# A change to a kernel

A Trainium2 kernel in raw Bass. Each change is traced through the code before it is run; then its result is given, and at the end why.

## The inputs

From the reference program:

~~~python
D_MODEL = 1024
BATCH = 1
SEQ = 1024
DEPTH = 1
DEC_BATCH = 8
DEC_SEQ = 1
PAST_LEN = 1024
PAGE_SIZE = 128
HEAD_DIM = 64
A_HEADS = 8
A_KV_HEADS = 4
A_GROUP = A_HEADS // A_KV_HEADS
D_ATTN = A_HEADS * HEAD_DIM
IDX_HEADS = 8
IDX_DIM = 64
TOPK_MAX = 256
Q_BLOCK = 128
N_BUCKETS = 32
MAX_DISTANCE = 128
H_HEADS = 8
H_KEY = 64
H_VAL = 64
D_HKEY = H_HEADS * H_KEY
D_HGRN = H_HEADS * H_VAL
HG_CHUNK = 64
D_MIX = D_ATTN + D_HGRN
EPS = 1e-6
SPLIT_WIDTHS = (D_ATTN, A_KV_HEADS * HEAD_DIM, A_KV_HEADS * HEAD_DIM, D_ATTN,
                IDX_HEADS * IDX_DIM, IDX_HEADS, IDX_DIM,
                D_HKEY, D_HKEY, D_HGRN, D_HGRN)
D_IN = sum(SPLIT_WIDTHS)
kernel_name = 'hymba_dsa_hgrn2_step'
F32 = jnp.float32
_drawn_inputs = setup_inputs
def setup_inputs(seed: int = 0) -> dict:
    key = jax.random.key(seed)
    ks = jax.random.split(key, 16)
    n_pages = PAST_LEN // PAGE_SIZE
    n_pool = (DEC_BATCH * n_pages * 5) // 4
    nrm = jax.random.normal
    page_table = jax.random.permutation(ks[0], n_pool)[:DEC_BATCH * n_pages]
    page_table = page_table.reshape(DEC_BATCH, n_pages).astype(jnp.int32)
    return {
        'x_prompt': nrm(ks[1], (BATCH, SEQ, D_MODEL), F32),
        'x_sample': nrm(ks[2], (DEC_BATCH, DEC_SEQ, D_MODEL), F32),
        'cache_k': nrm(ks[3], (DEPTH, n_pool, PAGE_SIZE, A_KV_HEADS, HEAD_DIM), F32),
        'cache_v': nrm(ks[4], (DEPTH, n_pool, PAGE_SIZE, A_KV_HEADS, HEAD_DIM), F32),
        'cache_ik': nrm(ks[5], (DEPTH, n_pool, PAGE_SIZE, IDX_DIM), F32),
        'state_hgrn': 0.5 * nrm(ks[6], (DEPTH, DEC_BATCH, H_HEADS, H_KEY, H_VAL), F32),
        'page_table': page_table,
        'rel_bias': 0.5 * nrm(ks[7], (N_BUCKETS, A_HEADS), F32),
        'ln_g': 1.0 + 0.1 * nrm(ks[8], (DEPTH, D_MODEL), F32),
        'w_in': nrm(ks[9], (DEPTH, D_MODEL, D_IN), F32) * D_MODEL ** -0.5,
        'q_norm_g': 1.0 + 0.1 * nrm(ks[10], (DEPTH, HEAD_DIM), F32),
        'k_norm_g': 1.0 + 0.1 * nrm(ks[11], (DEPTH, HEAD_DIM), F32),
        'hgrn_lb': nrm(ks[12], (DEPTH + 1, D_HKEY), F32),
        'hgrn_norm_g': 1.0 + 0.1 * nrm(ks[13], (DEPTH, H_VAL), F32),
        'w_out': nrm(ks[14], (DEPTH, D_MIX, D_MODEL), F32) * D_MIX ** -0.5,
    }
def setup_inputs(seed=0):
    import zlib
    import numpy as np
    out = dict(_drawn_inputs(seed))
    spreads = {}
    factors = {'rel_bias': 3.125, 'q_norm_g': 8.0}
    for name, (base, spread) in spreads.items():
        noise = np.random.default_rng([zlib.crc32(name.encode()), seed]).standard_normal(out[name].shape)
        drawn = base * np.exp(spread * noise) if base else spread * noise
        out[name] = __import__('jax').numpy.asarray(drawn.astype(out[name].dtype))
    for name, factor in factors.items():
        out[name] = (out[name] * factor).astype(out[name].dtype)
    return out
~~~

## The kernel

This version passes the check below. Parts that the changes do not touch are left out, as marked.

~~~python
import numpy as np
import concourse.bass as bass
from concourse import mybir
from contextlib import ExitStack
F32 = mybir.dt.float32
F32R = mybir.dt.float32r
BF16 = mybir.dt.bfloat16
F16 = mybir.dt.float16
I32 = mybir.dt.int32
ACT = mybir.ActivationFunctionType
ALU = mybir.AluOpType
AX = mybir.AxisListType
P = 128
D = 1024
KC = D // P
T = 1024
NT = T // P
SB = 8
TT = T + SB
# ... lines 20 to 25 left out
SUB = 32
# ... lines 27 to 31 left out
UW = 256
# ... lines 33 to 41 left out
def rows(i):
    return P if i < NT else SB
CHUNKS = [(0, 384), (384, 384), (768, 264)]
UNITS = [("ix", 0), ("iq", 0), ("iq", 1), ("gh", 0), ("hg", 0), ("hv", 0), ("hv", 1),
# ... lines 46 to 49 left out
NUO = D // UW
UIX = UNITS.index(("ix", 0))
XW = IH + HD
# ... lines 53 to 59 left out
MIX_AT = [35, 37, 39, 42, 45, 48, 53, 59]
MIX_ROWS_AT = [33, 33, 38, 41, 44, 47, 52, 57]
OUT_AT = [41, 43, 45, 47, 49, 51, 52, 54, 55, 58, 62]
# ... lines 63 to 70 stand in the diff
        return [(x, "T", b, c) for x, b, c in FRONT]
    if u == 1 or u == NU - 1:
        return []
# ... lines 74 to 82 left out
    return [(u, "N", i, 0) for i in range(NT + 1)]
JOB0 = [0]
for _u in range(NU + NUO):
# ... lines 86 to 97 stand in the diff
QUERIES_AT = JOB0[LAST] + 15
ROWS_AT = JOB0[LAST - 2]
BUILD_AT = {JOB0[LAST] + q: i for q, i in ((4, 0), (6, 1), (8, 2), (10, 3), (12, 4), (14, 5), (16, 6), (17, 7))}
BANK = [n % 4 if n < JOB0[LAST] else (n - JOB0[LAST]) % 2 for n in range(JOB0[NU])]
PREV = [max([m for m in range(n) if BANK[m] == BANK[n]], default=-1) for n in range(JOB0[NU])]
# ... lines 103 to 112 left out
CHUNK0 = [JOB0[u + 2] + 4 for u in HGU]
# ... lines 114 to 122 left out
def hymba_step(nc, x_prompt, x_sample, w_main, w_ix, cache_kt, cache_v, cache_ikt, state, pages,
# ... lines 124 to 126 left out
    with ExitStack() as ctx:
        cur = [16512]
# ... lines 129 to 132 left out
        def sb(name, shape, dt=F32):
            off = cur[0]
            cur[0] += (size(shape, dt) + 31) // 32 * 32
            assert cur[0] <= 229344, (name, cur[0])
            return at(name, shape, dt, off)
        def over(start, *parts):
            out = []
            for name, shape, dt in parts:
                out.append(at(name, shape, dt, start))
                start += (size(shape, dt) + 31) // 32 * 32
            out.append(start)
            return out
        def sem(name):
            return ctx.enter_context(nc.semaphore(name))
        def ge(eng, s, v):
            if v > 0:
                eng.wait_ge(s, v)
        IDN = sb("ident", [P])
# ... lines 151 to 155 left out
        STAT = sb("x_stats", [4, NT + 1])
        LG = sb("ln_gain", [KC])
# ... lines 158 to 174 left out
        SQK = sb("qk_square_sums", [3, NT + 1, 12])
        SHO = sb("ho_square_sums", [3, NT, 8])
        DE = sb("chunk_decay", [2, NT])
# ... lines 178 to 198 left out
        XR0 = cur[0]
        XH = sb("xT_high", [KC, TT], F32R)
        XL = sb("xT_low", [KC, TT], F32R)
        QS, KA, KB, _ = over(XR0, ("qT_stack", [AH, TT], F32R), ("kT_high", [KVH, TT], F32R),
                             ("kT_low", [KVH, TT], F32R))
        WR = sb("w_raw", [2, 4, UW])
        W0 = cur[0]
        VP = [over(W0 + o, (f"page_values_{x}", [NPG, UW], F32))[0]
              for x, o in enumerate((-8192, 0, 16384, 8192, 24576))]
        WH = sb("w_high", [2, KC, UW], F32R)
        WL = sb("w_low", [2, KC, UW], F32R)
        S0T, VBT, QHP, _e = over(W0 + 8192, ("state_in", [SB, NG, HD], F32), ("v_spread", [SB, NG, HD], F32),
                                 ("hq_padded", [SB * NG, BR], F32))
        assert _e <= cur[0]
        S0 = cur[0]
        SC = sb("scores", [SCW])
        SCS = sb("scores_sample", [PAST + 32])
        R0_ = cur[0]
        RB = sb("relu", [2, T])
        XB, _e = over(S0, ("x_rows", [6, D], F32))
        assert _e <= cur[0]
        MSK, = over(S0, ("mask", [SCW], BF16))[:1]
        HOR, HGR, HOSM, _e = over(S0 + SCW * 2, ("ho_in", [2, 512], F32), ("hgate_in", [2, 512], F32),
                                  ("ho_sample", [HD], F32))
        assert _e <= S0 + SCW * 4
        QR, KR, _ = over(S0 + SCW * 2, ("q_rows", [2, 512], F32), ("k_rows", [2, KVH, 2, HD], F32))
        SQ, _ = over(S0 + SCW * 2, ("square", [512], F32))
        XRS, YST, _ = over(S0 + SCW * 4, ("x_res", [2, UW], F32), ("y_rows", [2, UW], F32))
        MSKS, _e = over(S0 + SCW * 4, ("mask_sample", [PAST + 16], BF16))
        assert _e <= R0_, (_e, R0_)
        PTP, _e = over(S0 + SCW * 4, ("prob_T", [NPG, BR], F32))
        assert _e <= R0_, (_e, R0_)
        FB, QB, _ = over(R0_, ("decay_log", [T], F32), ("hq", [T], F32))
        PSM, _ = over(cur[0], ("prob_sample", [PAST + 4], F32))
        JK0 = cur[0]
        JK = sb("flag", [PAST + 8], F16)
        CU = sb("flag_count", [PAST + 8], F16)
        QRS, KRS, _e = over(JK0, ("q_rows_sample", [512], F32), ("k_rows_sample", [KVH, 2, HD], F32))
        assert _e <= cur[0]
        IKT2, _ = over(S0 + SCW * 4, ("index_keys_T2", [PAST], F32))
        JA, _ = over(JK0, ("square_junk", [D], BF16))
        AGR, _ = over(JK0, ("agate_in", [2, 512], F32))
        I0 = cur[0]
# ... lines 242 to 247 stand in the diff
        HV, HK, QI, ATB, HO, _e = over(I0, ("hv", [NT + 1, 512], F32), ("hk", [T], F32), ("q_decayed", [T], F32),
                               ("intra", [2, 2, P], F32), ("ho_rows", [NT, P], F32))
        QD, _ = over(_e - NT * P * 4, ("q_decayed_ref", [T], F32))
        assert _e <= cur[0], (_e, cur[0])
        OSM, _ = over(I0, ("out_by_head", [SB, UW], F32))
        AO, PB, _e = over(I0, ("attn_out", [NT + 1, 512], F32), ("prob", [3, T], F32))
        KP = [over(o, (f"page_keys_{x}", [2, 512], F32))[0]
              for x, o in enumerate((W0 - 8192, W0 - 4096, W0, W0 + 4096, S0 + SCW * 2, S0 + SCW * 2 + 4096))]
        QPD, JKS, CUS, _ = over(I0, ("q_padded", [2, SB, 32], F32), ("flag_sample", [PAST + 8], F16),
                                ("flag_count_sample", [PAST + 8], F16))
        assert _e <= cur[0]
        TRF, ANT, _ = over(cur[0], ("causal_add_f", [P], F32), ("antidiagonal", [P], F32))
# ... lines 260 to 266 stand in the diff
        KT = sb("k_ref", [NT * SUB * 10])
        KTN = sb("k_rows_h", [2, P])
        INM = sb("intra_mask", [2, P])
        ST_OFF = cur[0]
# ... lines 271 to 273 left out
        IXT, IKN, _e = over(H0, ("ix_T", [TT], F32), ("ik_rows", [NT + 1, HD], F32))
        IKT, _e = over(_e, ("index_keys_T", [3, PAST], F32))
        assert _e <= H0 + 8192 + 10240 + 1024
        IQP, _ = over(ST_OFF + 2048, ("iq_padded", [4, BR], F32))
        RSM, _e = over(H0, ("relu_sample", [PAST + 1], F32))
        BRAW, = over(R0_, ("bias_raw", [AH, NEAR], F32))[:1]
        BL, = over(R0_, ("bias_low", [AH, NEAR], F32R))[:1]
        VT, BH, PT0, PT1, _e = over(H0, ("values_T", [NT, UW], F32), ("bias_high", [AH, NEAR], F32R),
                                    ("pT_0", [NT, P], F32), ("pT_1", [NT, P], F32))
        assert _e <= cur[0], (_e, cur[0])
        PTS = [PT0, PT1, PT2]
        PSA = ctx.enter_context(nc.psum_tensor("psum", [P, 8 * 512], F32))
        def ps(bank, n=512, r=P, r0=0, o=0):
            return PSA[r0:r, bank * 512 + o:bank * 512 + o + n]
        d_q = nc.dram_tensor("q_spill", [TT, 512], F32).ap()
        d_k = nc.dram_tensor("k_spill", [TT, UW], F32).ap()
# ... lines 290 to 309 left out
        OH, REL, _ = over(ST_OFF, ("bucket_of_distance", [UL], F32), ("rel_bias", [AH], F32))
        def row0(i):
            return min(i, NT) * P
# ... lines 313 to 347 left out
        def inverse_root(eng, link, out, x, tmp, done=None):
            link(eng.tensor_scalar(out.bitcast(I32), x.bitcast(I32), -0.5, 1597463007.0, ALU.mult, ALU.add))
            for n in range(3):
                link(eng.tensor_tensor(tmp, out, out, ALU.mult))
                link(eng.tensor_tensor(tmp, tmp, x, ALU.mult))
                link(eng.tensor_scalar(tmp, tmp, -0.5, 1.5, ALU.mult, ALU.add))
                last = eng.tensor_tensor(out, out, tmp, ALU.mult)
                if n < 2 or done is None:
# ... lines 356 to 368 stand in the diff
            ref = b4[:, :, SUB // 2 - 1]
            for x in range(4):
# ... lines 371 to 394 left out
            last.then_inc(s["k_decayed_ready"], 1)
        def split_half(gp, u, h):
# ... lines 397 to 403 stand in the diff
            for h in range(2):
                split_half(gp, u, h)
        def load_rows(sp, i):
# ... lines 407 to 415 left out
            sp.dma_start(KR[:, sl, :, 0, :], d_k[row0(i):row0(i) + P, :].rearrange("t (h d) -> t h d", d=HD))\
                .then_inc(s[f"qk_rows_in{sl}"], 16)
            sp.dma_start(QR[:, sl, :], d_q[row0(i):row0(i) + P, :]).then_inc(s[f"qk_rows_in{sl}"], 16)
# ... lines 419 to 428 left out
        def load_key_pages(eng, numbers, n):
            first, x = n // SB * 4, n % 6
            if n < 2:
                eng.wait_ge(s["weights_low_ready"], 2 * NU)
            elif n < 4:
                eng.wait_ge(s["job_done"], JOB0[NU])
# ... lines 435 to 571 left out
        def gp_tail(gp, link, numbers):
            def roots(t):
                x, out, tmp = (t[:, k, :, :].rearrange("p i h -> p (i h)") for k in (0, 1, 2))
# ... lines 575 to 654 left out
        def act_query_tile(act, i):
# ... lines 656 to 658 left out
            act.activation(QS[HD:P, 1:AH:2, c], hi, ACT.Copy).then_inc(s["q_high_ready"], 1)
        def act_sample_queries(act):
            act.wait_ge(s["sample_q_transposed"], 1)
            act.wait_ge(s["sample_q_cleared"], 1)
            for kv2 in range(2):
                for g in range(2):
                    dst = bass.AP(QPD, kv2 * HD * 512 + 2 * kv2 + g, [[512, HD], [256 + 4, 2], [4 * 32, 2], [32 + 8, 4]])
                    src = ps(6, 32, (g + 1) * HD, g * HD)\
# ... lines 667 to 669 left out
        def act_bias(act):
            act.wait_ge(s["bias_in"], 16)
            act.wait_ge(s["intra_products_ready"], NT * NG)
            act.activation(BH[:, :, :], BRAW[:, :, :], ACT.Copy).then_inc(s["bias_high_ready"], 1)
        def mix_high(act, x):
            i = ORDER[x]
            for h in (1, 0):
                if h == 0 and i < NT:
                    act.wait_ge(s["mix_gated"], x + 1 - (x > ORDER.index(NT)))
                    src = AO[:, i, :]
                else:
                    act.wait_ge(s["mix_transposed"], 2 * x + h + 1)
                    src = ps(5 + h)
                src = src.rearrange("p (k t) -> p k t", t=P)[:, :, 0:rows(i)]
                act.activation(XH[:, 4 * h:4 * h + 4, row0(i):row0(i) + rows(i)], src, ACT.Copy)\
                    .then_inc(s["mix_high_ready"], 1)
        def act_tail(act, link, high_w):
            def sample(kind, b):
                if kind == "hgrn":
                    act.wait_ge(s["sample_hgrn_ready"], 1)
                    act.activation(ps(6, HD, BR, o=320), ps(6, HD, BR, o=256), ACT.Square, accum_out=MN[0:BR, 0:1])
                    act.activation(HOSM[0:BR, :], ps(6, HD, BR, o=256), ACT.Copy).then_inc(s["sample_hgrn_copied"], 1)
# ... lines 692 to 789 left out
        def dve_rows(dve, link, chain):
            dve.wait_ge(s["job_copied"], JOB0[UNITS.index(("q", 1)) + 1])
            x, out, tmp = (SQK[:, k, :, :].rearrange("p i h -> p (i h)") for k in (0, 1, 2))
# ... lines 793 to 808 left out
        def dve_tail(dve, link):
# ... lines 810 to 822 left out
            def mix_low(x):
                i = ORDER[x]
                c = slice(row0(i), row0(i) + rows(i))
                for n, h in enumerate((1, 0)):
                    dve.wait_ge(s["mix_high_ready"], 2 * x + n + 1)
                    src = AO[:, i, :] if h == 0 and i < NT else ps(5 + h)
                    src = src.rearrange("p (k t) -> p k t", t=P)[:, :, 0:rows(i)]
# ... lines 830 to 945 left out
        def pe_build(pe, i):
            pe.wait_ge(s["qk_normed"], i + 1)
            if i == 0:
                pe.wait_ge(s["job_copied"], JOB0[LAST])
# ... lines 950 to 963 left out
        def pe_tail(pe):
            def scores(m):
                t, h = tile(m), m % AH
                w = P * (t + 1)
                if m == 0:
                    pe.wait_ge(s["job_copied"], JOB0[NU])
# ... lines 970 to 1013 left out
            def mix(x):
# ... lines 1015 to 1020 left out
                for h in range(2):
                    ge(pe, s["mix_low_ready"], 2 * x)
                    for k in range(4):
                        rows_ = HOR[0:r, x % 2, :] if h else AO[0:r, i, :] if i == NT else AGR[0:r, x % 2, :]
                        src = rows_[:, k * P:(k + 1) * P]
                        last = pe.transpose(ps(5 + h, r, o=k * P), src, IDN[0:r, 0:r])
                    last.then_inc(s["mix_transposed"], 1)
            def out(y):
                v, x = OUTS[y]
                sl, i = (NU + v) % 2, ORDER[x]
                if x == 0:
                    pe.wait_ge(s["weights_low_ready"], 2 * (NU + v) + 2)
# ... lines 1033 to 1042 left out
            def sample(kind, b):
# ... lines 1044 to 1097 left out
                elif kind == "values":
                    pair, half = b // 2, b % 2
                    if half == 0:
                        for x in (2 * pair, 2 * pair + 1):
                            pe.wait_ge(s[f"pages_in{x % 6}"], KEY_PAGES[x % 6] + 128 * (x // 6 + 1))
                        ge(pe, s["sample_out_copied"], pair)
# ... lines 1104 to 1106 left out
                    out_ = [ps(6, UW, 32 * x + AH, 32 * x, pair % 2 * UW) for x in range(2)]
# ... lines 1108 to 1141 left out
        def _(sp):
            def load_x(g):
                for i in range(3 * g, 3 * g + 3):
                    sp.dma_start(x_buf(i)[0:rows(i)], x_rows(i)).then_inc(s[f"x_in{i}"], 16)
            load_x(0)
# ... lines 1147 to 1155 stand in the diff
            for dst, src in ((PT_[0:1, :], pages), (LBR[:, :, :], lbs), (BITF[:, :], c_bits),
                             (QG[:, :], q_g), (KG[:, :], k_g), (HNG[:, :], hn_g),
                             (E8[0:8, :], c_e8[0]), (E8H[0:8, :], c_e8[1]), (OH[0:32, :], c_oh), (REL[0:32, :], rel),
                             (INM[:, :, :], c_masks[:, 0:256]),
                             (HM[0:BR, :], c_masks[0:BR, 656:674]), (TRF[:, :], c_masks[:, 400:528]), (ANT[:, :], c_masks[:, 528:656])):
                sp.dma_start(dst, src).then_inc(s["const_in"], 16)
            load_weights(sp, 2)
            load_weights(sp, 3)
# ... lines 1164 to 1169 left out
            load_weights(sp, 4)
            staged = 0
            for u in range(3, NU):
                kind, a = UNITS[u]
                late = LATE if (u == 3 or u - 2 in HGU) and u < LAST else -1
                if u + 2 < NU and late < 0:
                    load_weights(sp, u + 2)
# ... lines 1177 to 1179 left out
                for q, (v, form, i, c) in enumerate(jobs(u)):
                    n = JOB0[u] + q
                    kind, a = UNITS[v]
                    if q == late and u + 2 < NU:
                        load_weights(sp, u + 2)
# ... lines 1185 to 1189 left out
                    if kind in STAGED:
                        ge(sp, s["job_copied"], n + 1)
# ... lines 1192 to 1195 left out
                        else:
                            dst = dst[row0(i):row0(i) + rows(i), a * UW:(a + 1) * UW]
                        sp.dma_start(dst, STG[0:rows(i), staged % 4, :]).then_inc(s[f"rows_out{staged % 4}"], 16)
                        staged += 1
                if kind == "hv":
                    ge(sp, s["job_copied"], JOB0[u + 1])
                    for hh in range(2):
                        src = HV[0:SB, NT, a * UW:(a + 1) * UW].rearrange("b (j h v) -> b h j v", h=2, v=HD)
                        sp.dma_start(d_hv.ap()[hh, :, 2 * a:2 * a + 2, :], src[:, hh]).then_inc(s["hv_out"], 16)
                if u - 3 in HGU[:NG - 1]:
                    j = HGU.index(u - 3)
                    ge(sp, s["chunk_output_copied"], NT * (j + 1))
# ... lines 1208 to 1211 left out
        def _(gp):
            chain = [0]
            def link(ins):
                chain[0] += 1
                ins.then_inc(s["gp_chain"], 1)
                gp.wait_ge(s["gp_chain"], chain[0])
# ... lines 1218 to 1221 left out
            def prep(j):
                if j < NG - 1:
                    gp.wait_ge(s["decay_sums_ready"], j + 1)
                    ge(gp, s["chunk_output_ready"], NT * j)
                    ge(gp, s["state_updated"], NT * j)
                    ge(gp, s["ho_out"], 16 * j)
# ... lines 1228 to 1244 left out
            def chunk(kind, j, c):
# ... lines 1246 to 1254 left out
            def load_index_keys(bp):
                if bp == 3:
                    gp.wait_ge(s["x_transposed"], 2 * KC)
                for g in range(NPG):
                    ge(gp, s[f"index_pages_in{bp}"], 16 * g)
# ... lines 1260 to 1263 left out
                        .then_inc(s[f"index_pages_in{bp}"], 16)
            gp.wait_ge(s["init_gp"], 3)
# ... lines 1266 to 1272 stand in the diff
            link(gp.tensor_scalar(PGX[:, :], PGX[:, :], float(HD), 0.0, ALU.mult, ALU.add))
            link(gp.tensor_tensor(PGX[:, :], PGX[:, :], ROWN[:, :], ALU.add))
# ... lines 1275 to 1284 left out
            for u in range(2, NU):
# ... lines 1286 to 1307 left out
                for n in range(JOB0[u], JOB0[u + 1]):
                    for event in EVENTS.get(n, ()):
                        chunk(*event)
                    if n == JOB0[LAST] + 8:
                        load_key_pages(gp, numbers, 1)
                    if u in HGU[1:] and n - JOB0[u] in (1, 3):
                        split_half(gp, u + 1, (n - JOB0[u]) // 2)
            gp_tail(gp, link, numbers)
        @block.scalar
        def _(act):
            chain = [0]
            def link(ins):
                chain[0] += 1
                ins.then_inc(s["act_chain"], 1)
                act.wait_ge(s["act_chain"], chain[0])
            def squares(i):
                r = rows(i)
                act.wait_ge(s[f"x_in{i}"], 16)
# ... lines 1326 to 1336 stand in the diff
                if u == 2:
                    act.wait_ge(s["job_done"], IX_JOBS)
                elif NU > u > 2:
                    act.wait_ge(s["job_done"], JOB0[u - 1])
                elif u == NU:
                    act.wait_ge(s["sample_values_done"], SB)
                elif u == NU + 1:
                    act.wait_ge(s["sample_values_done"], SB)
                    act.wait_ge(s["sample_attn_out"], 16 * KVH)
# ... lines 1346 to 1353 stand in the diff
                c = slice(j, j + 1)
                act.activation(KSS[:, j, :], FS[:, j, :], ACT.Identity, scale=NOML[:, c], bias=OML[:, c])
                act.activation(FS[:, j, :], FS[:, j, :], ACT.Identity, scale=OML[:, c], bias=LB[:, c])
                act.activation(HK[:, :], FB[:, :], ACT.Identity, scale=NOML[:, c], bias=OML[:, c])
                act.activation(FB[:, :], FB[:, :], ACT.Ln, scale=OML[:, c], bias=LB[:, c]).then_inc(s["decay_logs_ready"], 1)
# ... lines 1359 to 1368 left out
            def prep_heads(j):
                act.wait_ge(s["q_decayed_ready"], j + 1)
                for hh in range(2):
                    r = slice(hh * HD, hh * HD + HD)
                    last = act.activation(QT[r, hh, :], QD[r, :], ACT.Copy)
                last.then_inc(s["q_by_head_ready"], 1)
            def chunk(kind, j, c):
                n = NT * j + c
                if kind == "intra":
                    act.wait_ge(s["intra_products_ready"], n + 1)
                    ge(act, s["chunk_output_ready"], n - 1)
                    src = ps(6 + n % 2, 256).rearrange("p (i h t) -> p i h t", h=2, t=SUB)
                    for i in range(NSUB):
                        w = SUB * (i + 1)
                        act.activation(ATB[0:w, n % 2, :, i * SUB:(i + 1) * SUB], src[0:w, i], ACT.Copy)
                    act.activation(KTN[:, n % 2, :], ps(6 + n % 2, P, o=256), ACT.Copy).then_inc(s["intra_copied"], 1)
                elif kind == "keys":
                    act.wait_ge(s["state_part_ready"], n + 1)
                    ge(act, s["state_updated"], n - 1)
                    for hh in range(2):
                        r, o = slice(hh * HD, (hh + 1) * HD), hh * HD
                        last = act.activation(TMP[r, n % 2, o:o + HD], ps(5, HD, o + HD, o, o), ACT.Copy,
                                              scale=DE[r, 1, c:c + 1])
                    last.then_inc(s["state_part_decayed"], 1)
                else:
                    act.wait_ge(s["chunk_output_ready"], n + 1)
                    if c == 0:
                        ge(act, s["ho_out"], 16 * j)
                    if c == 0:
                        act.wait_ge(s["q_by_head_ready"], j + 1)
                    for hh in range(2):
                        act.activation(ps(4, HD, o=P + hh * HD), ps(4, HD, o=hh * HD), ACT.Square, scale=HD ** -0.5,
                                       accum_out=SHO[:, 0, c, 2 * j + hh:2 * j + hh + 1])
                    act.activation(HO[:, c, :], ps(4, P), ACT.Copy, scale=HD ** -0.5).then_inc(s["chunk_output_copied"], 1)
            staged = [0]
            def evac(unit, q):
# ... lines 1405 to 1410 left out
                if kind == "iq":
                    t0, cw = CHUNKS[c]
# ... lines 1413 to 1425 left out
                elif kind == "ix":
                    t0, cw = CHUNKS[c]
# ... lines 1428 to 1431 left out
                elif kind == "hg":
                    t0, cw = CHUNKS[c]
                    hi = min(T - t0, cw)
# ... lines 1435 to 1439 left out
                    last = act.activation(dst[:, t0:t0 + hi], ps(bank, hi), fn)
                    if c == 2:
                        last = act.activation(samp[:, a, :], ps(bank, SB, o=hi), fn)
                elif kind == "hv":
                    last = act.activation(HV[0:r, i, a * UW:(a + 1) * UW], ps(bank, UW, r), ACT.Copy)
                elif kind in STAGED:
                    g = staged[0]
                    ge(act, s[f"rows_out{g % 4}"], 16 * (g // 4))
                    last = act.activation(STG[0:r, g % 4, :], ps(bank, UW, r),
                                          ACT.Silu if kind in ("gh", "ga") else ACT.Copy)
                    if kind in ("q", "k"):
                        h0 = AH if kind == "k" else a * 4
                        for h in range(4):
                            last = act.activation(ps(bank, HD, r, o=UW + h * HD), ps(bank, HD, r, o=h * HD), ACT.Square,
# ... lines 1454 to 1456 left out
            def index_rows():
                act.wait_ge(s["job_copied"], IX_JOBS)
                act.activation(IKNEW[0:HD, :], IXT[0:HD, T:TT:2], ACT.Copy)
                act.activation(IKNEW[HD:P, :], IXT[0:HD, T + 1:TT:2], ACT.Copy).then_inc(s["new_index_keys_ready"], 1)
                for g, (lo, hi) in enumerate(((0, 5), (5, NT), (NT, NT + 1))):
                    act.wait_ge(s["index_rows_transposed"], min(g, 1) + 1)
                    r = rows(lo)
                    src = ps(6 + min(g, 1), 512, r)[:, (lo - 5 * min(g, 1)) * XW:(hi - 5 * min(g, 1)) * XW]\
                        .rearrange("p (i n) -> p i n", n=XW)
                    act.activation(IW[0:r, lo:hi, :], src[:, :, HD:XW], ACT.Copy, scale=float(IH ** -0.5 * HD ** -0.5))
                    act.activation(IKN[0:r, lo:hi, :], src[:, :, 0:HD], ACT.Copy).then_inc(s["index_rows_copied"], 1)
                act.wait_ge(s["bias_table_ready"], 1)
                act.activation(UT[0:AH, :], ps(4, UL, AH), ACT.Copy, scale=8.0).then_inc(s["bias_table_copied"], 1)
            def index_relu(m):
# ... lines 1471 to 1473 left out
                ge(act, s["index_scores_added"], m - 1)
                act.activation(RB[:, m % 2, 0:w], ps(4 + 2 * (m % 2), w), ACT.Relu).then_inc(s["index_relu_ready"], 1)
            def lower_bounds():
                act.wait_ge(s["init_dve"], 2)
                link(act.activation(LB[:, :], OML[:, :], ACT.Sigmoid))
                link(act.activation(OML[:, :], OML[:, :], ACT.Sigmoid, scale=-1.0))
                link(act.activation(NOML[:, :], OML[:, :], ACT.Copy, scale=-1.0))
            act.wait_ge(s["init_dve"], 1)
            act.activation(RI[:, 0, 0:1], CNT[:, 0:1], ACT.Square)
# ... lines 1483 to 1494 stand in the diff
                    high_w(u + 1)
                if u == HGU[0]:
# ... lines 1497 to 1508 stand in the diff
                    for m in ITEMS_AT.get(n, ()):
                        index_relu(m)
                    if n == SAMPLE_AT:
# ... lines 1512 to 1526 left out
                    for event in EVENTS.get(n, ()):
                        chunk(*event)
                    if n == BIAS_AT:
                        act_bias(act)
                    if n in BUILD_AT:
                        act_query_tile(act, BUILD_AT[n])
                        if n == JOB0[NU] - 1:
                            act.activation(RI[:, 0, 0:1], IDN[:, 0:1], ACT.Exp)
                    if n == QUERIES_AT:
                        act_sample_queries(act)
            act_tail(act, link, high_w)
        @block.vector
        def _(dve):
            chain = [0]
            def link(ins):
                chain[0] += 1
                ins.then_inc(s["dve_chain"], 1)
                dve.wait_ge(s["dve_chain"], chain[0])
            dve.memset(STAT[:, 0, :], 1.0)
# ... lines 1546 to 1550 left out
            def x_roots(g):
                c = slice(3 * g, 3 * g + 3)
                dve.wait_ge(s["x_squares_ready"], 3 * g + 3)
                x, y, tmp = STAT[:, 1, c], STAT[:, 3, c], STAT[:, 2, c]
                link(dve.tensor_scalar(x, STAT[:, 0, c], 1.0 / D, EPS, ALU.mult, ALU.add))
                link(dve.tensor_scalar(y.bitcast(I32), x.bitcast(I32), -0.5, 1597463007.0, ALU.mult, ALU.add))
# ... lines 1557 to 1575 stand in the diff
                dve.tensor_copy(BITI[:, :], BITF[:, :])
                dve.wait_ge(s["init_gp"], 4)
                number = CBI[:, SROUNDS:SROUNDS + 1]
# ... lines 1579 to 1584 left out
            def low_index(n, u, i, c):
                t0, cw = CHUNKS[c]
                dve.wait_ge(s["job_copied"], n + 1)
                if u == UIX:
                    hi = min(T - t0, cw)
                    for stack in (IB[0:HD, t0:t0 + hi], IA[HD:P, t0:t0 + hi]):
                        last = dve.tensor_tensor(stack, ps(BANK[n], hi, HD), f(IA[0:HD, t0:t0 + hi]), ALU.subtract)
                else:
                    lo, hi = max(2 * P - t0, 0), min(T - t0, cw)
                    j = 2 * UNITS[u][1] + i
                    dst = slice(t0 + lo - 2 * P, t0 + hi - 2 * P)
# ... lines 1596 to 1654 left out
            def masks():
                link(dve.tensor_tensor(CAND[:, 0:6], U[:, 0:6], XM[:, 0:6], ALU.bitwise_xor))
                count(lambda k: CAND[:, k:k + 1].bitcast(F32), ALU.is_gt, chain[0])
                chain[0] += 6
                link(dve.tensor_scalar(NEED[:, 0:6], CNT[:, 0:6], -1.0, float(TOPK), ALU.mult, ALU.add))
# ... lines 1660 to 1681 stand in the diff
                        if m == 0:
                            index_weights()
                        add_scores(m)
# ... lines 1685 to 1708 left out
            dve_tail(dve, link)
        @block.tensor
# ... lines 1711 to 1723 stand in the diff
                bank = 6 + n % 2
                v = HV[:, c, j * P:(j + 1) * P]
                if kind == "intra":
# ... lines 1727 to 1729 left out
                    ge(pe, s["intra_copied"], n - 1)
# ... lines 1731 to 1737 left out
                    pe.transpose(ps(bank, P, o=256), KT[:, o + c * P:o + (c + 1) * P], IDN[:, :]).then_inc(s["intra_products_ready"], 1)
                elif kind == "keys":
                    pe.wait_ge(s["intra_copied"], n + 1)
                    ge(pe, s["state_part_decayed"], n)
                    pe.matmul(ps(5, P), KTN[:, n % 2, :], v, start=True, stop=True).then_inc(s["state_part_ready"], 1)
                else:
                    ge(pe, s["state_updated"], n)
                    ge(pe, s["chunk_output_copied"], n)
# ... lines 1746 to 1755 left out
            def index_item(m):
# ... lines 1757 to 1764 left out
                ge(pe, s["index_relu_ready"], m - 1)
# ... lines 1766 to 1771 left out
            def index_rows():
                pe.wait_ge(s["job_copied"], IX_JOBS)
                pe.wait_ge(s["x_low_ready"], KC * 3)
                for g, (lo, hi) in enumerate(((0, 5), (5, NT + 1))):
                    for i in range(lo, hi):
                        last = pe.transpose(ps(6 + g, XW, rows(i), o=(i - lo) * XW), IXT[0:XW, row0(i):row0(i) + rows(i)],
                                            IDN[0:XW, 0:XW])
# ... lines 1779 to 1799 left out
            def unit(group):
                begun = set()
                for q, (u, form, i, c) in enumerate(jobs(group)):
                    w, sl = width(u), u % 2
                    n = JOB0[group] + q
                    m = PREV[n]
                    if u not in begun:
                        begun.add(u)
                        pe.wait_ge(s["weights_low_ready"], 2 * u + 2)
                    if m >= 0:
# ... lines 1810 to 1821 stand in the diff
                        for x, ww in ((XH, WH), (XL, WH), (XH, WL)):
                            first, final = k == 0 and x is XH and ww is WH, k == KC - 1 and ww is WL
                            if form == "T":
                                t0, cw = CHUNKS[c]
                                m_ = XW if u == UIX else P
                                last = pe.matmul(ps(BANK[n], cw, m_), ww[:, sl, k, i * P:i * P + m_], x[:, k, t0:t0 + cw],
                                                 start=first, stop=final)
# ... lines 1829 to 1837 stand in the diff
                        sample_index()
                    if n == SAMPLE_SUM_AT:
                        sample_index_sum()
                    for event in EVENTS.get(n, ()):
                        chunk(*event)
# ... lines 1843 to 1846 left out
            transpose_x(0, range(KC))
# ... lines 1848 to 1852 left out
def _columns():
# ... lines 1854 to 1856 left out
    for kind, a in UNITS:
# ... lines 1858 to 1861 left out
        else:
            out.append([(part[kind] + a * UW, UW)])
# ... lines 1864 to 1930 left out
~~~

## The check

Each version is built for the chip and then run in the instruction-level simulator with its race detector on. The run must end, and the outputs must be finite and agree with the reference within bounds. A version can fail by a data race, a semaphore race, a deadlock, NaN or inf, wrong values, a read of memory that it has not written, or a refusal by the build. The simulator fills memory that was never written with NaN and refuses most reads of bytes that still belong to an earlier tile.

## Change 1, to the kernel above

~~~diff
--- before.py
+++ after.py
@@ -63,8 +63,11 @@
 HIGH_AT = {37: 0, 45: 1}
 def width(u):
     return XW if u == UIX else UW
-FRONT = [(0, 0, 0), (1, 0, 0), (1, 1, 0), (0, 0, 1), (0, 0, 2), (1, 0, 1), (1, 1, 1), (1, 0, 2), (1, 1, 2)]
-IX_JOBS = 5
+FRONT = [(x, b, c) for c in range(3) for x, b in ((0, 0), (1, 0), (1, 1))]
+IX_JOBS = 7
+X_AT = {(2, 3): (1, range(4)), (2, 7): (1, range(4, 8)), (4, 7): (2, range(4)), (5, 3): (2, range(4, 8))}
+def x_bank(c, k):
+    return (4, 5, 6, 7, 1, 2, 3, 4)[k] if c == 0 else 4 + k % 4
 def jobs(u):
     kind = UNITS[u][0] if u < NU else "out"
     if u == 0:
@@ -86,12 +89,12 @@
     JOB0.append(JOB0[-1] + len(jobs(_u)))
 LOWS = JOB0[3]
 ITEMS = [(t, 4 * half + h) for half in range(2) for t in range(2, NT) for h in range(4)]
-GROUPS = {6: [0], 7: [1], 8: [2], 9: [3], 10: [4], 11: [5], 12: [6], 13: [7, 8], 14: [9], 15: [10], 16: [11]}
+GROUPS = {8: [0], 9: [1], 10: [2], 11: [3], 12: [4], 13: [5, 6], 14: [7], 15: [8], 16: [9], 17: [10], 18: [11]}
 ITEMS_AT = {n: [4 * g + x for g in gs for x in range(4)] for n, gs in GROUPS.items()}
-KEYS_ROWS_AT, SAMPLE_AT, SAMPLE_SUM_AT = 5, 22, 23
+KEYS_ROWS_AT, SAMPLE_AT, SAMPLE_SUM_AT = 7, 22, 23
 def lows_for(t, h):
     chunk = t // 3
-    return max(IX_JOBS, (3, 7, 9)[chunk] if h < 4 else JOB0[2] + 2 * chunk + 2)
+    return max(IX_JOBS, (3, 6, 9)[chunk] if h < 4 else JOB0[2] + 2 * chunk + 2)
 LAST = NU - 2
 NUMBERS_AT = UNITS.index(("hg", 1))
 BIAS_AT = JOB0[LAST] + 12
@@ -242,6 +245,7 @@
         IQS = sb("iqT_stack", [IH, T - 2 * P], F32R)
         IA = sb("ikT_high_low", [T], F32R)
         IB = sb("ikT_low_high", [T], F32R)
+        WR1, = over(I0, ("w_raw_1", [2, 4, UW], F32))[:1]
         XB2, _ = over(I0 + IH // 2 * (T - 2 * P) * 4, ("x_rows_2", [3, D], F32))
         def x_buf(i):
             return XB[:, i, :] if i < 6 else XB2[:, i - 6, :]
@@ -260,7 +264,6 @@
         VN, PN, DG, _e = over(cur[0] - 2048, ("v_new", [UW], F32), ("prob_new", [BR], F32), ("diag", [BR], F32))
         assert _e <= cur[0]
         PT2, = over(cur[0], ("pT_2", [NT, P], F32))[:1]
-        XD, = over(cur[0] + 1024, ("x_scale_diag", [2, 3, P], F32))[:1]
         STG = sb("stage", [4, UW])
         H0 = cur[0]
         QT = sb("q_ref", [2, T])
@@ -356,13 +359,16 @@
                     link(last)
                 else:
                     last.then_inc(done, 1)
+        def raw(u):
+            return WR1 if u == 1 else WR
         def load_weights(sp, u):
             w = width(u)
             for h in range(2):
                 n = 2 * u + h
-                ge(sp, s["weights_low_ready"], n - 1)
+                if u > 1:
+                    sp.wait_ge(s["weights_low_ready"], n - 1)
                 src = w_ix[h] if u == UIX else w_main[u if u < UIX else u - 1, h]
-                sp.dma_start(WR[:, h, :, 0:w], src).then_inc(s[f"weights_in{h}"], 16)
+                sp.dma_start(raw(u)[:, h, :, 0:w], src).then_inc(s[f"second_weights_in{h}" if u == 1 else f"weights_in{h}"], 16)
         def exponents(eng):
             b4 = FB[:, :].rearrange("p (n t) -> p n t", t=SUB)
             b8 = FB[:, :].rearrange("p (c t) -> p c t", t=P)
@@ -397,7 +403,7 @@
             w = width(u)
             gp.wait_ge(s["weights_high_ready"], 2 * u + h + 1)
             for k in range(4):
-                last = gp.tensor_tensor(WL[:, u % 2, 4 * h + k, 0:w], WR[:, h, k, 0:w],
+                last = gp.tensor_tensor(WL[:, u % 2, 4 * h + k, 0:w], raw(u)[:, h, k, 0:w],
                                         f(WH[:, u % 2, 4 * h + k, 0:w]), ALU.subtract)
             last.then_inc(s["weights_low_ready"], 1)
         def split_w(gp, u):
@@ -1147,9 +1153,9 @@
             sp.dma_start(IDN[:, :], c_ident).then_inc(s["ident_in"], 16)
             load_weights(sp, 0)
             sp.dma_start(LG[:, :], bass.AP(ln_g.tensor, 0, [[1, P], [P, KC]]), allow_slow_non_contiguous=True).then_inc(s["gain_in"], 16)
+            load_weights(sp, 1)
             load_x(1)
             load_x(2)
-            load_weights(sp, 1)
             for hh in range(2):
                 sp.dma_start(PGX[hh * HD:(hh + 1) * HD, :].rearrange("p (a g) -> p a g", g=NPG),
                              bass.AP(pages.tensor, hh * NPG, [[0, HD], [2 * NPG, SB // 2], [1, NPG]])).then_inc(s["page_rows_in"], 16)
@@ -1266,7 +1272,7 @@
             gp.iota(CBI[:, SROUNDS:SROUNDS + 1], [[0, 1]], base=0, channel_multiplier=1).then_inc(s["init_gp"], 1)
             for hh in range(2):
                 link(gp.iota(ROWN[hh * HD:(hh + 1) * HD, :], [[0, SB // 2 * NPG]], base=0, channel_multiplier=1))
-            gp.wait_ge(s["x_scale_ready"], 3)
+            gp.wait_ge(s["x_rows_scaled"], 2)
             split_w(gp, 0)
             split_w(gp, 1)
             gp.wait_ge(s["page_rows_in"], 32)
@@ -1326,11 +1332,14 @@
                 ge(act, s["x_squares_ready"], i)
                 act.activation(JA[0:r, :], x_buf(i)[0:r], ACT.Square,
                                accum_out=STAT[0:r, 0, i:i + 1]).then_inc(s["x_squares_ready"], 1)
+            def scale_rows(i):
+                act.wait_ge(s["x_roots_ready"], i // 3 + 1)
+                act.activation(x_buf(i), x_buf(i), ACT.Copy, scale=STAT[:, 3, i:i + 1]).then_inc(s["x_rows_scaled_act"], 1)
             def high_x(c, ks):
                 t0, cw = CHUNKS[c]
                 for k in ks:
                     act.wait_ge(s["x_transposed"], KC * c + k + 1)
-                    act.activation(XH[:, k, t0:t0 + cw], ps(4 + k % 4, cw), ACT.Copy, scale=LG[:, k:k + 1])\
+                    act.activation(XH[:, k, t0:t0 + cw], ps(x_bank(c, k), cw), ACT.Copy, scale=LG[:, k:k + 1])\
                         .then_inc(s["x_high_ready"], 1)
             def high_w(u):
                 w = width(u)
@@ -1346,8 +1355,11 @@
                 elif u > NU + 1:
                     act.wait_ge(s["out_done"], OEND[u - NU - 2])
                 for h in range(2):
-                    act.wait_ge(s[f"weights_in{h}"], 16 * (u + 1))
-                    act.activation(WH[:, u % 2, 4 * h:4 * h + 4, 0:w], WR[:, h, :, 0:w], ACT.Copy)\
+                    if u == 1:
+                        act.wait_ge(s[f"second_weights_in{h}"], 16)
+                    else:
+                        act.wait_ge(s[f"weights_in{h}"], 16 * max(u, 1))
+                    act.activation(WH[:, u % 2, 4 * h:4 * h + 4, 0:w], raw(u)[:, h, :, 0:w], ACT.Copy)\
                         .then_inc(s["weights_high_ready"], 1)
             def prep_log(j):
                 act.wait_ge(s["job_copied"], JOB0[HGU[j] + 1])
@@ -1483,12 +1495,12 @@
             for i in range(3):
                 squares(i)
             high_w(0)
+            scale_rows(2)
+            act.wait_ge(s["gain_in"], 16)
+            high_x(0, range(4))
+            high_w(1)
+            high_x(0, range(4, KC))
             for i in range(3, 6):
-                squares(i)
-            act.wait_ge(s["gain_in"], 16)
-            high_x(0, range(KC))
-            high_w(1)
-            for i in range(6, NT + 1):
                 squares(i)
             for u in (0, *range(2, NU)):
                 if 1 < u < NU - 1 and u - 2 not in HGU[:NG - 1]:
@@ -1497,12 +1509,22 @@
                     lower_bounds()
                 for q in range(len(jobs(u))):
                     n = JOB0[u] + q
+                    if n == 1:
+                        for i in (6, 7):
+                            squares(i)
+                        scale_rows(5)
+                    if n == 2:
+                        squares(NT)
+                    if (n, 3) in X_AT:
+                        high_x(*X_AT[n, 3])
                     evac(u, q)
+                    if n == 3:
+                        scale_rows(7)
+                    if (n, 7) in X_AT:
+                        high_x(*X_AT[n, 7])
                     if u - 2 in HGU[:NG - 1] and q == HIGH_BEHIND:
                         high_w(u + 1)
-                    if n < 4:
-                        high_x(1 + n // 2, range(4 * (n % 2), 4 * (n % 2) + 4))
-                    if n == 4:
+                    if n == IX_JOBS - 1:
                         high_w(2)
                     if n == KEYS_ROWS_AT:
                         index_rows()
@@ -1557,19 +1579,20 @@
                 for n in range(3):
                     link(dve.tensor_tensor(tmp, y, y, ALU.mult))
                     link(dve.scalar_tensor_tensor(tmp, tmp, -0.5, x, ALU.mult, ALU.mult))
-                    link(dve.scalar_tensor_tensor(y, tmp, 1.5, y, ALU.add, ALU.mult))
-            def x_scale(g):
-                if g == 2:
-                    dve.wait_ge(s["x_transposed"], KC)
-                for i in range(3 * g, 3 * g + 3):
-                    r = rows(i)
-                    dve.tensor_scalar(XD[0:r, g % 2, i % 3, 0:r], IDN[0:r, 0:r], STAT[0:r, 3, i:i + 1], None, ALU.mult)\
-                        .then_inc(s["x_scale_ready"], 1)
+                    last = dve.scalar_tensor_tensor(y, tmp, 1.5, y, ALU.add, ALU.mult)
+                    if n < 2:
+                        link(last)
+                last.then_inc(s["x_roots_ready"], 1)
+                dve.wait_ge(s["x_roots_ready"], g + 1)
+            def scale_rows(i):
+                r = rows(i)
+                dve.tensor_scalar(x_buf(i)[0:r], x_buf(i)[0:r], STAT[0:r, 3, i:i + 1], None, ALU.mult)\
+                    .then_inc(s["x_rows_scaled"], 1)
             def low_x(c, ks):
                 t0, cw = CHUNKS[c]
                 for k in ks:
                     dve.wait_ge(s["x_high_ready"], KC * c + k + 1)
-                    dve.scalar_tensor_tensor(XL[:, k, t0:t0 + cw], ps(4 + k % 4, cw), LG[:, k:k + 1],
+                    dve.scalar_tensor_tensor(XL[:, k, t0:t0 + cw], ps(x_bank(c, k), cw), LG[:, k:k + 1],
                                              f(XH[:, k, t0:t0 + cw]), ALU.mult, ALU.subtract).then_inc(s["x_low_ready"], 1)
             def constants():
                 dve.wait_ge(s["const_in"], CONSTS_IN)
@@ -1660,22 +1683,27 @@
                 for k, sc, w in tiles:
                     dve_mask(dve, link, k, P, sc, w, JK, CU, MSK[:, SC0[k + 2]:SC0[k + 2] + w])
                     dve.wait_ge(s["masks_ready"], k + 1)
-            dve.wait_ge(s["ident_in"], 16)
             x_roots(0)
-            x_scale(0)
-            x_roots(1)
-            x_scale(1)
+            for i in (0, 1):
+                scale_rows(i)
             dve.wait_ge(s["gain_in"], 16)
             low_x(0, range(KC))
-            x_roots(2)
-            x_scale(2)
+            x_roots(1)
+            for i in (3, 4):
+                scale_rows(i)
             for u in (0, 2, 3):
                 for q, (v, form, i, c) in enumerate(jobs(u)):
                     n = JOB0[u] + q
+                    if (n, 3) in X_AT:
+                        low_x(*X_AT[n, 3])
                     if n < LOWS:
                         low_index(n, v, i, c)
-                    if n < 4:
-                        low_x(1 + n // 2, range(4 * (n % 2), 4 * (n % 2) + 4))
+                    if (n, 7) in X_AT:
+                        low_x(*X_AT[n, 7])
+                    if n == 2:
+                        x_roots(2)
+                        for x in (6, NT):
+                            scale_rows(x)
                     if n == 4:
                         constants()
                     for m in ITEMS_AT.get(n, ()):
@@ -1711,13 +1739,16 @@
         def _(pe):
             def transpose_x(c, ks):
                 t0, cw = CHUNKS[c]
-                pe.wait_ge(s["x_scale_ready"], 3 * c + 3)
+                if c == 0 and ks[0] == 0:
+                    pe.wait_ge(s["ident_in"], 16)
+                pe.wait_ge(s["x_rows_scaled"], 2 * c + 2)
+                pe.wait_ge(s["x_rows_scaled_act"], c + 1)
                 for k in ks:
-                    ge(pe, s["x_low_ready"], KC * c + k - 3)
+                    if c > 0 or k == 7:
+                        pe.wait_ge(s["x_low_ready"], KC * c + k - 3 if c > 0 else 1)
                     for i in range(3 * c, 3 * c + 3):
                         r = rows(i)
-                        last = pe.matmul(ps(4 + k % 4, r, o=row0(i) - t0), x_buf(i)[0:r, k * P:(k + 1) * P],
-                                         XD[0:r, c % 2, i % 3, 0:r], start=True, stop=True)
+                        last = pe.transpose(ps(x_bank(c, k), r, o=row0(i) - t0), x_buf(i)[0:r, k * P:(k + 1) * P], IDN[0:r, 0:r])
                     last.then_inc(s["x_transposed"], 1)
             def chunk(kind, j, c):
                 n = NT * j + c
@@ -1810,12 +1841,12 @@
                         pe.wait_ge(s["job_copied"], m + 1)
                         if m < LOWS:
                             pe.wait_ge(s["index_low_ready"], m + 1)
-                    if group == 0 and n > 0:
+                    if group == 0 and n > 0 and u > 0:
                         pe.wait_ge(s["x_low_ready"], KC * (c + 1))
                     items = ITEMS_AT.get(n - 1, ())
                     for k in range(KC):
-                        if n == 0:
-                            pe.wait_ge(s["x_low_ready"], k + 1)
+                        if group == 0 and u == UIX:
+                            pe.wait_ge(s["x_low_ready"], KC * c + k + 1)
                         if k % 2 == 1:
                             for item in items[(k - 1) * len(items) // KC:(k + 1) * len(items) // KC]:
                                 index_item(item)
@@ -1829,9 +1860,11 @@
                             else:
                                 last = pe.matmul(ps(BANK[n], w, rows(i)), x[:, k, row0(i):row0(i) + rows(i)],
                                                  ww[:, sl, k, 0:w], start=first, stop=final)
+                        if k < KC - 1 and (n, k) in X_AT:
+                            transpose_x(*X_AT[n, k])
                     last.then_inc(s["job_done"], 1)
-                    if n < 4:
-                        transpose_x(1 + n // 2, range(4 * (n % 2), 4 * (n % 2) + 4))
+                    if (n, KC - 1) in X_AT:
+                        transpose_x(*X_AT[n, KC - 1])
                     if n == KEYS_ROWS_AT:
                         index_rows()
                     if n == SAMPLE_AT:
~~~

### Trace

1. The diff, in order.
- `FRONT`, `IX_JOBS`: jobs now go chunk by chunk; `X_AT` and `x_bank` place the x transposes, and chunk 0 also uses banks 1 to 3.
- `GROUPS`, `KEYS_ROWS_AT`, `lows_for`: index items and index rows start two jobs later.
- `WR1` overlays I0; `XD` goes away.
- `load_weights`, `split_half` and `high_w` use `raw(u)` and `second_weights_in{h}`.
- SP loads weights 1 earlier; gp waits on `x_rows_scaled`.
- ACT and DVE scale x rows in place; `x_roots_ready`, `x_rows_scaled` and `x_rows_scaled_act` are new.
- PE transposes through `IDN` and waits on `ident_in`; job waits on `x_low_ready` change.

2. Job order by hand. `FRONT` gives n=0 ix c0, n=1 and 2 iq c0, n=3 ix c1, n=4 and 5 iq c1, n=6 ix c2, n=7 and 8 iq c2. The last ix job is 6, so `IX_JOBS = 7` is the right count. `high_w(2)` runs at n=6 after `evac`, waits `job_done` 7, and overwrites weight slot 0 only after its last reader. The slot of unit 1 is untouched until unit 3.

3. Does `WR1` collide? It holds 2*4*256*4 = 8192 bytes from I0. `XB2` starts at I0 + 4*768*4 = I0+12288 with `IH` 8, so they are disjoint. The first 8192 bytes are also IQS, written for iq jobs from n=1. Job 1 waits `weights_low_ready` 4, which follows both gp halves of unit 1, each of which follows ACT's read. The IQS evacuation follows job 1. That reuse is ordered.

4. Weight counts. Unit 0 raises `weights_in{h}` to 16, unit 2 to 32, unit 3 to 48. The wait is `16 * max(u, 1)`: 16, 32, 48. Unit 1 has its own semaphore, so two DMAs in flight do not share a count, which the Trainium skill's DMA page warns about. Unit 2 waits `weights_low_ready` 3 and 4 before rewriting `WR`; unit 0 finished at 2. Correct. The creation of the `s` names stands in lines left out and cannot be decided here.

5. In-place scaling. Could a row be scaled before ACT squares it? `x_roots(g)` waits `x_squares_ready` 3g+3, so all squares of the group have finished; its last instruction raises `x_roots_ready`, and DVE waits for g+1 before `scale_rows`. ACT waits `i // 3 + 1`: 1, 2, 3 for rows 2, 5, 7. This covers both the read of STAT and the overwrite of a row that ACT itself read. Only row 8 is short, and DVE handles it with `[0:r]`; ACT's three are full. `ACT.Copy` with a per-partition scale is the form `high_x` uses.

6. Scaled counts. DVE scales 0,1 then 3,4 then 6,8: 2, 4, 6. ACT counts 1, 2, 3. `transpose_x` waits `2*c+2` and `c+1`, matching exactly. The DVE wait on `ident_in` was dropped; PE takes it before the first transpose, whose operand is now `IDN` itself.

7. Banks of chunk 0: 4,5,6,7,1,2,3,4. Only k=7 reuses one, and it waits `x_low_ready` 1, which follows ACT's and DVE's reads of k=0. Could job 1, 2 or 3 write banks 1 to 3 while k=4..6 are being read? Job 0 waits `KC * c + k + 1` up to 8 inside its k loop, so all low reads are over before job 1 issues. Job 0 itself writes bank 0. No conflict remains.

8. Chunk 1. After k=3 of job 2, transposes k=0..3 wait `x_low_ready` 5..8. Bank 4's latest user was chunk 0's k=7, needing 8, while the k=0 wait says 5. Job 0 already demanded 8 on this queue, so it closes. For k=4 the wait is 9, chunk 1's k=0. Chunk 2 waits 13..16, then 17..20, each naming the previous user. Job 2 keeps its accumulation in bank 2, and the transposes write banks 4 to 7, so their flags clear no bits of it, by the zero region in the Trainium skill's PSUM page.

9. Deadlock around job 2. PE mid-job needs `x_rows_scaled` 4 and act 2. DVE scales 3,4 before its loop; ACT scales 5 at n=1 before `evac(0, 1)`, with only job 0 needed earlier. Then ACT runs `high_x(1, 0..3)` before `evac(2)`, and DVE `low_x` before `low_index(2)`; PE returns to finish job 2. Transposes 4..7 follow. The consumers wait in the same order as PE produces.

10. Chunk 2. `x_roots(2)` sits in DVE at n=2 after `low_x(1, 4..7)`; ACT's squares 6,7 at n=1 and 8 at n=2 come before. ACT scales row 7 after `evac(0, 3)`. PE job 3 needs `x_low_ready` 9..16, supplied by DVE at n=2. After job 4 PE issues k=0..3; ACT reads them after `evac(0, 4)`, DVE after `low_index(4)`. In job 5 after k=3, PE waits 17, which needs only job 4 evacuated. `constants()` then delays DVE but waits on constant loads and gp initialisation, neither shown to need job 5. ACT and DVE take chunk 2's k=4..7 before evacuating job 5. Job 6 needs 17..24. No cycle.

11. Index rows. At job 7, PE waits `job_copied` 7 and `x_low_ready` 24, so banks 6 and 7 are free of chunk 2 and IXT is complete. Items begin during job 9. `lows_for` gives max(7, 3 or 6 or 9) for the first half, and jobs 3c to 3c+2 complete chunk c of both keys and queries. The second half waits on unit 2, unchanged. `GROUPS` has groups 0 to 11 once each and ends at 18, PE work in job 19, before `SAMPLE_AT` 22.

12. Moved lifetimes. Do late reads of x rows meet other tiles? `XB` holds rows 0..5; gp's load over it waits `x_transposed` 16, exactly chunks 0 and 1. Scores follow item work from job 9. `XB2` is covered by unit 2's IQS writes, n≥9, after job 5's transposes. `JA` squares end at n=2, before the masks use that space.

13. Weighing. No fault was met in the printed lines. The riskiest new access is PE's write of chunk 0 into job banks 1 to 3, closed by job 0's wait for `x_low_ready` 8. The unseen semaphore table leaves a small doubt. A pass is expected.

Verdict before the run: it passes the check (chance of passing: 84 in 100).

### Result

The version passed the check. It also gave the right result on a Trainium2 chip.

## Why change 1 passed

A near version failed with a semaphore race:

~~~text
SemaphoreRace: Activation (I-2642) waits for semaphore $104 weights_in0 >= 16, which can be met by SP (I-196) (incremented it to 16) and also by SP (I-199) (incremented it to 32): on hardware the wait may pass after either.
~~~

From that version to this one:

~~~diff
--- before.py
+++ after.py
@@ -369,5 +369,5 @@
                     sp.wait_ge(s["weights_low_ready"], n - 1)
                 src = w_ix[h] if u == UIX else w_main[u if u < UIX else u - 1, h]
-                sp.dma_start(raw(u)[:, h, :, 0:w], src).then_inc(s[f"weights_in{h}"], 16)
+                sp.dma_start(raw(u)[:, h, :, 0:w], src).then_inc(s[f"second_weights_in{h}" if u == 1 else f"weights_in{h}"], 16)
         def exponents(eng):
             b4 = FB[:, :].rearrange("p (n t) -> p n t", t=SUB)
@@ -1356,5 +1356,8 @@
                     act.wait_ge(s["out_done"], OEND[u - NU - 2])
                 for h in range(2):
-                    act.wait_ge(s[f"weights_in{h}"], 16 * (u + 1))
+                    if u == 1:
+                        act.wait_ge(s[f"second_weights_in{h}"], 16)
+                    else:
+                        act.wait_ge(s[f"weights_in{h}"], 16 * max(u, 1))
                     act.activation(WH[:, u % 2, 4 * h:4 * h + 4, 0:w], raw(u)[:, h, :, 0:w], ACT.Copy)\
                         .then_inc(s["weights_high_ready"], 1)
~~~

The place that could most easily have broken is the weight load for unit 1. Before the change, `ge(sp, s["weights_low_ready"], n - 1)` also ran for unit 1, so SP waited for 1 and then 2, the end of unit 0's split, before it issued that load. The change gives unit 1 its own buffer, `WR1`, and puts the wait under `if u > 1:`, so unit 1's load has none and the DMAs for units 0 and 1 can be in flight together.

In the near version both raised `weights_in{h}`. ACT's first wait, `weights_in0 >= 16`, could then be met by the increment to 16 (SP I-196) or by the one to 32 (I-199). The message names exactly that, and the Trainium skill's DMA page says the same of two DMAs in flight on one semaphore: 16 summed increments do not say whose data has landed.

This version sends unit 1 to `second_weights_in{h}`, waited at 16, and renumbers the rest with `16 * max(u, 1)`: 16, 32, 48 for units 0, 2, 3. Unit 2's load still waits for `weights_low_ready` 3 and 4, after unit 0's increment was consumed, so each wait has one producer.

The trace in hindsight. The forecast was right. Step 4 decided it: it separates unit 1's count, recounts 16, 32, 48, and cites the in-flight rule that the near version broke. In step 12 the masks use the space of `JA` through `JK`, the flag tile at JK0 that `masks()` hands to `dve_mask`. Steps 4 and 12 rest on left-out lines for the semaphore table and gp's loads; the pass settles the table's names for this build.

To carry over. When a wait counts only one DMA's increments and a change lets a second DMA be issued with nothing to order it after those increments or after that wait, check that the two raise different semaphores, and recount every later wait on the one that lost an increment.
